# Attention inner loop: output accumulator moved to another PSUM bank and score products issued two query tiles ahead

A Trainium2 kernel in raw Bass, reviewed for correctness before it was run.

## The reference

~~~python
import math
import jax, jax.numpy as jnp
from jax import lax
import numpy as np
D_MODEL = 1024
BATCH = 1
SEQ = 1024
DEPTH = 2
CHUNK = 64
HEAD_DIM = 64
RMS_EPS = 1e-6
NEG_INF = -1e30
N_HEADS_A = (D_MODEL // 2) // HEAD_DIM
LEFT_CHUNKS_A = 8
REL_CLIP_A = 256
N_HEADS_B = (D_MODEL // 2) // HEAD_DIM
N_KV_B = max(1, N_HEADS_B // 4)
WINDOW_B = 128
BAND_B = WINDOW_B // CHUNK
T5_BUCKETS = 32
T5_MAX_DIST = 128
D_QA = N_HEADS_A * HEAD_DIM
D_QB = N_HEADS_B * HEAD_DIM
D_KVB = N_KV_B * HEAD_DIM
D_IN_AB = 3 * D_QA + D_QB + 2 * D_KVB
D_AB = D_QA + D_QB
SPLITS_AB = (D_QA, 2 * D_QA, 3 * D_QA, 3 * D_QA + D_QB, 3 * D_QA + D_QB + D_KVB)
GMLP_BLOCK = 128
C_GROUPS = 8
C_WIDTH = D_MODEL
D_FF_DENSE = ((8 * D_MODEL // 3 + 255) // 256) * 256
N_EXPERTS = 8
TOP_K = 2
D_FF_EXPERT = 7 * D_MODEL // 2
kernel_name = "hybrid_chunk_stream_encoder"
def rmsnorm(x, g):
    xf = x.astype(jnp.float32)
    y = xf * lax.rsqrt(jnp.mean(xf * xf, axis=-1, keepdims=True) + RMS_EPS)
    return (y * g.astype(jnp.float32)).astype(x.dtype)
def to_chunks(t):
    b, s, h, d = t.shape
    return t.reshape(b, s // CHUNK, CHUNK, h, d).transpose(0, 3, 1, 2, 4)
def chunk_band(t, n_left):
    b, h, nc, c, d = t.shape
    tp = jnp.pad(t, ((0, 0), (0, 0), (n_left, 0), (0, 0), (0, 0)))
    idx = jnp.arange(nc)[:, None] + jnp.arange(n_left + 1)[None, :]
    band = tp[:, :, idx]
    return band.reshape(b, h, nc, (n_left + 1) * c, d)
def band_valid(nc, n_left):
    ok = (jnp.arange(nc)[:, None] - n_left + jnp.arange(n_left + 1)[None, :]) >= 0
    return jnp.repeat(ok, CHUNK, axis=1)[:, None, :]
def band_rel(n_left):
    s = jnp.arange(CHUNK)[:, None]
    m = jnp.arange((n_left + 1) * CHUNK)[None, :]
    return (n_left * CHUNK + s - m).astype(jnp.int32)
def t5_bucket(rel):
    nb = T5_BUCKETS // 2
    ret = jnp.where(rel < 0, nb, 0)
    n = jnp.abs(rel)
    max_exact = nb // 2
    large = max_exact + (jnp.log(jnp.maximum(n, 1).astype(jnp.float32) / max_exact)
                         / math.log(T5_MAX_DIST / max_exact) * (nb - max_exact)).astype(jnp.int32)
    large = jnp.minimum(large, nb - 1)
    return ret + jnp.where(n < max_exact, n, large)
def chunk_rel_attention(q, k, v, rel_table):
    b, s, h, d = q.shape
    nc = s // CHUNK
    qc = to_chunks(q)
    kb = chunk_band(to_chunks(k), LEFT_CHUNKS_A)
    vb = chunk_band(to_chunks(v), LEFT_CHUNKS_A)
    logits = jnp.einsum('bhncd,bhnmd->bhncm', qc, kb,
                        preferred_element_type=jnp.float32) * (d ** -0.5)
    rel = jnp.clip(band_rel(LEFT_CHUNKS_A), -REL_CLIP_A, REL_CLIP_A) + REL_CLIP_A
    bias = rel_table.astype(jnp.float32)[:, rel]
    logits = jnp.where(band_valid(nc, LEFT_CHUNKS_A), logits + bias[:, None], NEG_INF)
    p = jax.nn.softmax(logits, axis=-1)
    o = jnp.einsum('bhncm,bhnmd->bhncd', p.astype(vb.dtype), vb)
    return o.transpose(0, 2, 3, 1, 4).reshape(b, s, h * d)
def swa_sink_attention(q, k, v, t5_table, sinks):
    b, s, hq, d = q.shape
    kv = k.shape[2]
    g = hq // kv
    nc = s // CHUNK
    qc = q.reshape(b, nc, CHUNK, kv, g, d).transpose(0, 3, 4, 1, 2, 5)
    kb = chunk_band(to_chunks(k), BAND_B - 1)
    vb = chunk_band(to_chunks(v), BAND_B - 1)
    logits = jnp.einsum('bkgncd,bknmd->bkgncm', qc, kb,
                        preferred_element_type=jnp.float32) * (d ** -0.5)
    bias = t5_table.astype(jnp.float32)[t5_bucket(band_rel(BAND_B - 1))]
    bias = bias.transpose(2, 0, 1).reshape(kv, g, 1, CHUNK, BAND_B * CHUNK)
    logits = jnp.where(band_valid(nc, BAND_B - 1), logits + bias, NEG_INF)
    sink = sinks.astype(jnp.float32).reshape(kv, g, 1, 1, 1)
    mx = jnp.maximum(jnp.max(logits, axis=-1, keepdims=True), sink)
    e = jnp.exp(logits - mx)
    p = e / (jnp.sum(e, axis=-1, keepdims=True) + jnp.exp(sink - mx))
    o = jnp.einsum('bkgncm,bknmd->bkgncd', p.astype(vb.dtype), vb)
    return o.transpose(0, 3, 4, 1, 2, 5).reshape(b, s, hq * d)
def mixer_ab(h, w_in, rel_table_a, sinks_b, w_out, t5_table):
    b, s, _ = h.shape
    proj = h @ w_in
    qa, ka, va, qb, kb, vb = jnp.split(proj, SPLITS_AB, axis=-1)
    ya = chunk_rel_attention(qa.reshape(b, s, N_HEADS_A, HEAD_DIM),
                             ka.reshape(b, s, N_HEADS_A, HEAD_DIM),
                             va.reshape(b, s, N_HEADS_A, HEAD_DIM), rel_table_a)
    yb = swa_sink_attention(qb.reshape(b, s, N_HEADS_B, HEAD_DIM),
                            kb.reshape(b, s, N_KV_B, HEAD_DIM),
                            vb.reshape(b, s, N_KV_B, HEAD_DIM), t5_table, sinks_b)
    return jnp.concatenate([ya, yb], axis=-1) @ w_out
def mixer_c(h, w_in, v_norm_g, w_spatial, b_spatial, w_out):
    b, s, _ = h.shape
    uv = jax.nn.gelu(h @ w_in)
    u, v = jnp.split(uv, 2, axis=-1)
    v = rmsnorm(v, v_norm_g)
    nblk = s // GMLP_BLOCK
    v = v.reshape(b, nblk, GMLP_BLOCK, C_GROUPS, C_WIDTH // C_GROUPS)
    cpos = jnp.arange(GMLP_BLOCK) // CHUNK
    mask = cpos[:, None] >= cpos[None, :]
    ws = jnp.where(mask[None], w_spatial, 0).astype(v.dtype)
    sv = jnp.einsum('gij,bnjgc->bnigc', ws, v) + b_spatial.T[None, None, :, :, None].astype(v.dtype)
    return (u * sv.reshape(b, s, C_WIDTH)) @ w_out
def dense_swiglu(h, w_gate, w_up, w_down):
    return (jax.nn.silu(h @ w_gate) * (h @ w_up)) @ w_down
def moe_swiglu(h, w_router, w_gate_e, w_up_e, w_down_e):
    b, s, d = h.shape
    xt = h.reshape(-1, d)
    logits = (xt @ w_router).astype(jnp.float32)
    top_val, top_idx = lax.top_k(logits, TOP_K)
    gates = jax.nn.softmax(top_val, axis=-1)
    flat_e = top_idx.reshape(-1)
    order = jnp.argsort(flat_e)
    tok = order // TOP_K
    sizes = jnp.bincount(flat_e, length=N_EXPERTS).astype(jnp.int32)
    xs = xt[tok]
    hg = lax.ragged_dot(xs, w_gate_e, sizes)
    hu = lax.ragged_dot(xs, w_up_e, sizes)
    ys = lax.ragged_dot(jax.nn.silu(hg) * hu, w_down_e, sizes)
    ys = ys * gates.reshape(-1)[order][:, None].astype(ys.dtype)
    out = jnp.zeros_like(xt).at[tok].add(ys)
    return out.reshape(b, s, d)
def setup_inputs(seed: int = 0) -> dict:
    key = jax.random.key(seed)
    ks = jax.random.split(key, 24)
    f32 = jnp.float32
    d = D_MODEL
    def nrm(k, shape, scale):
        return jax.random.normal(k, shape, f32) * scale
    def gain(k, n):
        return 1.0 + 0.02 * jax.random.normal(k, (n,), f32)
    return {
        "x": nrm(ks[0], (BATCH, SEQ, d), 1.0),
        "norm1_l0": gain(ks[1], d),
        "w_in_l0": nrm(ks[2], (d, D_IN_AB), d ** -0.5),
        "rel_bias_a_l0": nrm(ks[3], (N_HEADS_A, 2 * REL_CLIP_A + 1), 0.1),
        "sinks_b_l0": nrm(ks[4], (N_HEADS_B,), 0.5),
        "w_out_l0": nrm(ks[5], (D_AB, d), D_AB ** -0.5),
        "norm2_l0": gain(ks[6], d),
        "ffn_gate_l0": nrm(ks[7], (d, D_FF_DENSE), d ** -0.5),
        "ffn_up_l0": nrm(ks[8], (d, D_FF_DENSE), d ** -0.5),
        "ffn_down_l0": nrm(ks[9], (D_FF_DENSE, d), D_FF_DENSE ** -0.5),
        "norm1_l1": gain(ks[10], d),
        "w_in_l1": nrm(ks[11], (d, 2 * C_WIDTH), d ** -0.5),
        "v_norm_l1": gain(ks[12], C_WIDTH),
        "w_spatial_l1": nrm(ks[13], (C_GROUPS, GMLP_BLOCK, GMLP_BLOCK), GMLP_BLOCK ** -0.5),
        "b_spatial_l1": 1.0 + 0.1 * jax.random.normal(ks[14], (C_GROUPS, GMLP_BLOCK), f32),
        "w_out_l1": nrm(ks[15], (C_WIDTH, d), C_WIDTH ** -0.5),
        "norm2_l1": gain(ks[16], d),
        "router_l1": nrm(ks[17], (d, N_EXPERTS), d ** -0.5),
        "exp_gate_l1": nrm(ks[18], (N_EXPERTS, d, D_FF_EXPERT), d ** -0.5),
        "exp_up_l1": nrm(ks[19], (N_EXPERTS, d, D_FF_EXPERT), d ** -0.5),
        "exp_down_l1": nrm(ks[20], (N_EXPERTS, D_FF_EXPERT, d), D_FF_EXPERT ** -0.5),
        "t5_bias": nrm(ks[21], (T5_BUCKETS, N_HEADS_B), 0.1),
        "final_norm": gain(ks[22], d),
    }
def reference(x, norm1_l0, w_in_l0, rel_bias_a_l0, sinks_b_l0, w_out_l0, norm2_l0,
              ffn_gate_l0, ffn_up_l0, ffn_down_l0, norm1_l1, w_in_l1, v_norm_l1,
              w_spatial_l1, b_spatial_l1, w_out_l1, norm2_l1, router_l1, exp_gate_l1,
              exp_up_l1, exp_down_l1, t5_bias, final_norm):
    layer_params = [
        ((norm1_l0, w_in_l0, rel_bias_a_l0, sinks_b_l0, w_out_l0),
         (norm2_l0, ffn_gate_l0, ffn_up_l0, ffn_down_l0)),
        ((norm1_l1, w_in_l1, v_norm_l1, w_spatial_l1, b_spatial_l1, w_out_l1),
         (norm2_l1, router_l1, exp_gate_l1, exp_up_l1, exp_down_l1)),
    ]
    h = x
    for layer in range(DEPTH):
        mix_p, ffn_p = layer_params[layer]
        if layer % 2 == 0:
            g1, w_in, rel_a, sinks, w_out = mix_p
            h = h + mixer_ab(rmsnorm(h, g1), w_in, rel_a, sinks, w_out, t5_bias)
            g2, wg, wu, wd = ffn_p
            h = h + dense_swiglu(rmsnorm(h, g2), wg, wu, wd)
        else:
            g1, w_in, vg, ws, bs, w_out = mix_p
            h = h + mixer_c(rmsnorm(h, g1), w_in, vg, ws, bs, w_out)
            g2, wr, weg, weu, wed = ffn_p
            h = h + moe_swiglu(rmsnorm(h, g2), wr, weg, weu, wed)
    return rmsnorm(h, final_norm)
_drawn_inputs = setup_inputs
def setup_inputs(seed=0):
    import zlib
    import numpy as np
    out = dict(_drawn_inputs(seed))
    spreads = {}
    factors = {'norm1_l0': 4.27,
     'rel_bias_a_l0': 2.74,
     'sinks_b_l0': 8.0,
     'v_norm_l1': 49.698,
     'final_norm': 22.537,
     'norm2_l0': 8.0,
     'norm1_l1': 4.22,
     'b_spatial_l1': 3.507,
     'norm2_l1': 16.334,
     't5_bias': 3.315}
    for name, (base, spread) in spreads.items():
        noise = np.random.default_rng([zlib.crc32(name.encode()), seed]).standard_normal(out[name].shape)
        drawn = base * np.exp(spread * noise) if base else spread * noise
        out[name] = __import__('jax').numpy.asarray(drawn.astype(out[name].dtype))
    for name, factor in factors.items():
        out[name] = (out[name] * factor).astype(out[name].dtype)
    return out
~~~

## The kernel before

This version passed the check below.

Parts that the change does not touch are left out, as marked.

~~~python
from contextlib import ExitStack
import numpy as np
import concourse.bass as bass
from concourse import mybir
F32 = mybir.dt.float32
F32R = mybir.dt.float32r
U32 = mybir.dt.uint32
I32 = mybir.dt.int32
ALU = mybir.AluOpType
ACT = mybir.ActivationFunctionType
AX = mybir.AxisListType
P = 128
D = 1024
T = 1024
KD = D // P
HALF = T // 2
NT = T // P
CHUNK = 64
HD = 64
NEG = -1e30
EPS = 1e-6
LEFT_A, LEFT_B = 8, 1
TILES_A = (LEFT_A + 2) * CHUNK // P
TILES_B = 2
REL_CLIP = 256
PAIRS_A = PAIRS_B = 4
F_DENSE = 2816
F_EXP = 3584
NE = 8
NG = 8
CAP = 384
WIDTHS = (240, 256, 272, 288, 304, 336, CAP)
PIECES = -(-T // CAP)
NCAND = PIECES * NE
SLOTS = 2 * T + CAP
# ... lines 36 to 44 left out
EXT_A = P + TILES_A * P - 1
EXT_B = P + TILES_B * P - 1
def build(nc, io):
    ctx = ExitStack()
    with ctx:
        def sem(name):
            return ctx.enter_context(nc.semaphore(name))
        def sb(name, shape, dt=F32, scope=ctx):
            return scope.enter_context(nc.sbuf_tensor(name, shape, dt))
# ... lines 54 to 64 left out
        ps = ctx.enter_context(nc.psum_tensor("ps", [P, 8 * 512], F32))
# ... lines 66 to 85 left out
        t5s = sb("t5s", [32, 8], F32, s0)
        onehot = sb("onehot", [32, EXT_B], F32, s0)
        extB = sb("extB", [8, EXT_B], F32, s0)
        never = sb("never", [CHUNK, 8, P], F32, s0)
        s0.close()
        vv = sb("vv", [P, NT, D])
        s1 = ExitStack()
        xh, xl = (sb(n, [P, KD, T], F32R, s1) for n in ("xh", "xl"))
        yT = sb("yT", [P, KD, T], F32, s1)
        s1a = ExitStack()
        sq = sb("sq", [P, 2, HALF], F32, s1a)
        tb = sb("tb", [P, 2, HALF], F32, s1a)
        rs = sb("rs", [P, HALF], F32, s1a)
        rstd = sb("rstd", [P, HALF], F32, s1a)
        s1a.close()
        s1b = ExitStack()
        bias = sb("bias", [P, 2, TILES_A * P], F32, s1b)
        prob = sb("prob", [P, 2, 2, TILES_A * P], F32, s1b)
        pth = sb("pth", [P, 2, TILES_A * P], F32R, s1b)
        ptl = sb("ptl", [P, 2, TILES_A * P], F32R, s1b)
        stat = sb("stat", [P, 2, 8], F32, s1b)
        sinks = sb("sinks", [P, 8], F32, s1b)
        sinkp = sb("sinkp", [P, 2], F32, s1b)
        s1b.close()
        s1.close()
        s2 = ExitStack()
        st = sb("st", [P, 2, HALF], F32, s2)
        xdh, xdl = (sb(n, [P, KD, HALF], F32R, s2) for n in ("xdh", "xdl"))
        ah, al = (sb(n, [P, F_DENSE // P, HALF], F32R, s2) for n in ("ah", "al"))
        s2.close()
        s3 = ExitStack()
        sb("under_xh_xl_yT", [P, 3 * KD * T], F32, s3)
        vgain = sb("vgain", [P, D], F32, s3)
        vgh, vgl = (sb(n, [P, NT, P], F32R, s3) for n in ("vgh", "vgl"))
        ut = sb("ut", [P, T], F32, s3)
        wsh, wsl = (sb(n, [P, NG, P], F32R, s3) for n in ("wsh", "wsl"))
        bsp = sb("bsp", [P, NG, P], F32, s3)
        vstat = sb("vstat", [P, 5, NT], F32, s3)
        s3.close()
        s4 = ExitStack()
        sb("under_norm", [P, 3 * KD * T + 6 * HALF], F32, s4)
        rows = sb("rows", [P, 4, 512], F32, s4)
        rw = sb("rw", [P, KD * NE], F32, s4)
        rwh, rwl = (sb(n, [P, KD * NE], F32R, s4) for n in ("rwh", "rwl"))
        below = sb("below", [P, P], F32, s4)
        tokid = sb("tokid", [P, NT], U32, s4)
        iota8 = sb("iota8", [P, NT, NE], F32, s4)
        lg = sb("lg", [P, NT, NE], F32, s4)
        top8 = sb("top8", [P, NT, 8], F32, s4)
        topi = sb("topi", [P, NT, 8], U32, s4)
        topf = sb("topf", [P, NT, 2], F32, s4)
        pick = sb("pick", [P, 2, NT, NE], F32, s4)
        sent = sb("sent", [P, NT, NE], F32, s4)
        place0 = sb("place0", [P, 3, NE], F32, s4)
        before = sb("before", [P, NT + 1, NE], F32, s4)
        place = sb("place", [P, NT, NE], F32, s4)
        placed = sb("placed", [P, 2, NT, NE], F32, s4)
        slotf = sb("slotf", [P, 2, NT], F32, s4)
        gt = sb("gt", [P, 3, NT], F32, s4)
        zlist = sb("zlist", [P, SLOTS // P], U32, s4)
        cand = sb("cand", [1, 6, NCAND], F32, s4)
        icnt = sb("icnt", [1, NCAND + 1], F32, s4)
        eq = sb("eq", [1, NCAND + 1, NCAND], F32, s4)
        itf = sb("itf", [1, 3, NCAND + 1], F32, s4)
        s4.close()
        pk = sq[0:1].rearrange("p a c -> p (a c)")[:, 0:(NCAND + 1) * NCAND].rearrange("p (i c) -> p i c", c=NCAND)
        s5 = ExitStack()
        mst = sb("mst", [P, 2, CAP], F32, s5)
        exh, exl = (sb(n, [P, KD, CAP], F32R, s5) for n in ("exh", "exl"))
        mah, mal = (sb(n, [P, F_EXP // P, CAP], F32R, s5) for n in ("mah", "mal"))
        s5.close()
        s6 = ExitStack()
        fg = sb("fg", [P, D], F32, s6)
        y1, y2, hr, fo = (sb(n, [P, 2, D], F32, s6) for n in ("y1", "y2", "hr", "fo"))
        fstat = sb("fstat", [P, 3, NT], F32, s6)
        s6.close()
        h_d = nc.dram_tensor("h_d", [P, KD, T], F32)
        xrow_d = nc.dram_tensor("xrow_d", [T, D], F32)
        hrow_d = nc.dram_tensor("hrow_d", [T, D], F32)
        yrow_d = nc.dram_tensor("yrow_d", [SLOTS, D], F32)
        tok_d = nc.dram_tensor("tok_d", [SLOTS, 1], U32)
        extA_d = nc.dram_tensor("extA_d", [8, EXT_A], F32)
        extB_d = nc.dram_tensor("extB_d", [8, EXT_B], F32)
        tabA_d = nc.dram_tensor("tabA_d", [8, P, TILES_A * P], F32)
        tabB_d = nc.dram_tensor("tabB_d", [8, P, TILES_B * P], F32)
        raw = [sem(f"raw{j}") for j in range(4)]
        hi_done, lo_done = sem("hi_done"), sem("lo_done")
        unit_used = sem("unit_used")
        past = sem("past")
        cst = sem("cst"); setup_in = sem("setup_in"); ext_ready = sem("ext_ready")
        ext_st = sem("ext_st"); tab_ld = sem("tab_ld")
        tab_st = sem("tab_st"); t5_mm = sem("t5_mm"); gain_in = sem("gain_in")
        x_in = sem("x_in")
        n_sq, n_squ, n_rs, n_rstd = sem("n_sq"), sem("n_squ"), sem("n_rs"), sem("n_rstd")
        n_t, n_hi, n_lo = sem("n_t"), sem("n_hi"), sem("n_lo")
        bank_full, pj_hi, pj_lo = sem("bank_full"), sem("pj_hi"), sem("pj_lo")
        bias_in, sink_in, sink_cp = sem("bias_in"), sem("sink_in"), sem("sink_cp")
        sc, ttr, nmax, ex, es, st2, pn = (sem(n) for n in ("sc", "ttr", "nmax", "ex", "es", "st2", "pn"))
        tr, pt_hi, pt_lo, pv, y_a, y_d = (sem(n) for n in ("tr", "pt_hi", "pt_lo", "pv", "y_a", "y_d"))
        sp_hi, sp_lo, h_in, op_mm, op_add = (sem(n) for n in ("sp_hi", "sp_lo", "h_in", "op_mm", "op_add"))
        r_in, r_hi, r_lo, lg_mm, lg_cp, r_own, rk_mm = (sem(n) for n in ("r_in", "r_hi", "r_lo", "lg_mm", "lg_cp", "r_own", "rk_mm"))
        g_exp, r_cst, slots_ok, items_ok, tok_z, tok_st = (sem(n) for n in ("g_exp", "r_cst", "slots_ok", "items_ok", "tok_z", "tok_st"))
        tr_mm, row_cp, row_st = sem("tr_mm"), sem("row_cp"), [sem(f"row_st{b}") for b in range(4)]
        list_in, x_got, xt_mm, x_hi, x_lo = (sem(n) for n in ("list_in", "x_got", "xt_mm", "x_hi", "x_lo"))
        y_cp, yt_mm, yst_cp, y_st = (sem(n) for n in ("y_cp", "yt_mm", "yst_cp", "y_st"))
        f_in, f_norm, items_done, f_add, f_sq, f_root, f_own, r_own_p = (sem(n) for n in ("f_in", "f_norm", "items_done", "f_add", "f_sq", "f_root", "f_own", "r_own_p"))
        y_z = sem("y_z")
        f_got, f_out = ([sem(f"{n}{b}") for b in range(2)] for n in ("f_got", "f_out"))
        silu_done, mul_done, act_hi, act_lo, y_add = (sem(n) for n in ("silu_done", "mul_done", "act_hi", "act_lo", "y_add"))
        ws_in, ws_masked, ws_hi, ws_lo, g_in, h_st = (sem(n) for n in ("ws_in", "ws_masked", "ws_hi", "ws_lo", "g_in", "h_st"))
        v_gelu, v_sq, v_stat, v_norm, v_hi, v_lo = (sem(n) for n in ("v_gelu", "v_sq", "v_stat", "v_norm", "v_hi", "v_lo"))
        u_gelu, sv_mm, z_add, v_root = (sem(n) for n in ("u_gelu", "sv_mm", "z_add", "v_root")); tabw = sem("tabw")
        def load_units(sp, src, q, c):
            for j in (2 * c, 2 * c + 1):
                if not (isinstance(q, int) and q == 0):
                    sp.wait_ge(lo_done, 4 * q + j - 3)
                sp.dma_start(wraw[:, j], src[:, j - 2 * c]).then_inc(raw[j], 16)
        def hi_part(act, q, j):
            act.wait_ge(raw[j], 16 * q + 16)
            if not (isinstance(q, int) and q == 0):
                act.wait_ge(unit_used, 4 * q + j - 3)
            act.activation(wh[:, j], wraw[:, j], ACT.Copy).then_inc(hi_done, 1)
        def lo_part(dve, q, j):
            dve.wait_ge(hi_done, 4 * q + j + 1)
            dve.tensor_tensor(wl[:, j], wraw[:, j], wh[:, j].bitcast(F32),
                              ALU.subtract).then_inc(lo_done, 1)
        def product(pe, out, a_hi, a_lo, b_hi, b_lo, first, last):
            pe.matmul(out, a_hi, b_hi, start=first, stop=False)
            pe.matmul(out, a_hi, b_lo, start=False, stop=False)
            return pe.matmul(out, a_lo, b_hi, start=False, stop=last)
        def wtile(w, j, k):
            return w[:, j, k * P:(k + 1) * P]
        def norm_act(act, n, src, half, dst, whole=None):
            cols = slice(half * HALF, half * HALF + HALF)
            for k in range(KD):
                if 8 * n + k - 1 > 0:
                    act.wait_ge(n_squ, 8 * n + k - 1)
                act.activation(sq[:, k % 2], src[:, k, cols], ACT.Square).then_inc(n_sq, 1)
            act.wait_ge(n_squ, 8 * n + 8)
            act.activation(rs[:], bank(7), ACT.Sqrt, bias=epsc[:, 0:1], scale=1.0 / D).then_inc(n_rs, 1)
            for k in range(KD):
                act.wait_ge(n_t, 8 * n + k + 1)
                act.activation(dst(0, k), whole[:, k, cols] if whole else tb[:, k % 2], ACT.Copy).then_inc(n_hi, 1)
        def norm_dve(dve, n, src, half, g, dst, whole=None):
            cols = slice(half * HALF, half * HALF + HALF)
            dve.wait_ge(n_rs, n + 1)
            dve.reciprocal(rstd[:], rs[:]).then_inc(n_rstd, 1)
            dve.wait_ge(n_rstd, n + 1)
            def low(k):
                dve.wait_ge(n_hi, 8 * n + k + 1)
                dve.tensor_tensor(dst(1, k), whole[:, k, cols] if whole else tb[:, k % 2], dst(0, k).bitcast(F32), ALU.subtract).then_inc(n_lo, 1)
            for k in range(KD):
                if 8 * n + k - 1 > 0:
                    dve.wait_ge(n_lo, 8 * n + k - 1)
                dve.scalar_tensor_tensor(whole[:, k, cols] if whole else tb[:, k % 2], src[:, k, cols], gains[:, g, k:k + 1], rstd[:],
                                         ALU.mult, ALU.mult).then_inc(n_t, 1)
                if k >= 1:
                    low(k - 1)
            low(KD - 1)
        def norm_pe(pe, n):
            for k in range(KD):
                pe.wait_ge(n_sq, 8 * n + k + 1)
                pe.matmul(bank(7), ones[:], sq[:, k % 2], start=k == 0, stop=k == KD - 1).then_inc(n_squ, 1)
        def xdst(half):
            return lambda part, k: (xh, xl)[part][:, k, half * HALF:half * HALF + HALF]
        def proj_qk_pe(pe, q, j, b):
            pe.wait_ge(lo_done, 4 * q + j + 1)
            for half in range(2):
                c = slice(half * HALF, half * HALF + HALF)
                for k in range(KD):
                    mm = product(pe, bank(b + half), wtile(wh, j, k), wtile(wl, j, k), xh[:, k, c], xl[:, k, c],
                                 k == 0, k == KD - 1)
                mm.then_inc((bank_full, unit_used)[half], 1)
        def proj_v_pe(pe, q, j, b, units):
            pe.wait_ge(lo_done, 4 * q + j + units)
            for t in range(NT):
                o = bank(b + t // 4, P, P * (t % 4))
                c = slice(t * P, t * P + P)
                for k in range(KD):
                    mm = product(pe, o, xh[:, k, c], xl[:, k, c], wtile(wh, j, k), wtile(wl, j, k),
                                 k == 0, k == KD - 1)
                if t == 3:
                    mm.then_inc(bank_full, 1)
            mm.then_inc(unit_used, units)
        def evac_pairs(hi, lo, b):
            if len(hi.shape) == 3:
                return [(bank(b + g).rearrange("p (a c) -> p a c", c=P), hi[:, 4 * g:4 * g + 4], lo[:, 4 * g:4 * g + 4])
                        for g in range(2)]
            return [(bank(b + g), hi[:, g * HALF:g * HALF + HALF], lo[:, g * HALF:g * HALF + HALF]) for g in range(2)]
        def evac_act(act, m, used, hi, lo, b):
            for g, (src, h_, _) in enumerate(evac_pairs(hi, lo, b)):
                if g == 0:
                    act.wait_ge(bank_full, m + 1)
                else:
                    act.wait_ge(unit_used, used)
                act.activation(h_, src, ACT.Copy).then_inc(pj_hi, 1)
        def evac_dve(dve, e, hi, lo, b):
            for g, (src, h_, l_) in enumerate(evac_pairs(hi, lo, b)):
                dve.wait_ge(pj_hi, e + g + 1)
                dve.tensor_tensor(l_, src, h_.bitcast(F32), ALU.subtract).then_inc(pj_lo, 1)
        Y_OUT = bank(5, 256, 256)
        def tiles_of(t, n):
            return min(t + 1, n)
        def attend_pe(pe, p, e, n):
            def scores(t, h):
                nk = tiles_of(t, n)
                if t >= 1:
                    pe.wait_ge(ttr, 16 * p + 2 * t + h - 1)
                hp = slice(h * HD, h * HD + HD)
                tc = slice(t * P, t * P + P)
                k0 = (t + 1 - nk) * P
                for c0 in range(0, nk * P, 512):
                    w = min(512, nk * P - c0)
                    kc = slice(k0 + c0, k0 + c0 + w)
                    mm = product(pe, bank(2 * h, w, c0), qh[hp, tc], ql[hp, tc], kh[hp, kc], kl[hp, kc], True, True)
                mm.then_inc(sc, 1)
            pe.wait_ge(pj_lo, e)
            scores(0, 0)
            scores(0, 1)
            for t in range(NT):
                nk = tiles_of(t, n)
                if t + 1 < NT:
                    scores(t + 1, 0)
                    scores(t + 1, 1)
                if t >= 1:
                    pe.wait_ge(y_a, 8 * p + t)
                    pe.wait_ge(y_d, 8 * p + t)
                for h in range(2):
                    pe.wait_ge(pn, 16 * p + 2 * t + h + 1)
                    if t >= 1:
                        pe.wait_ge(pt_lo, 16 * p + 2 * t + h - 1)
                    for kk in range(nk):
                        mm = pe.transpose(bank(4 + 2 * h, P, P * kk), prob[:, t % 2, h, kk * P:kk * P + P], ident[:])
                    mm.then_inc(tr, 1)
                pe.wait_ge(pt_lo, 16 * p + 2 * t + 2)
                for kk in range(nk):
                    vt = t + 1 - nk + kk
                    mm = product(pe, Y_OUT, vh[:, vt], vl[:, vt], pth[:, :, kk * P:kk * P + P],
                                 ptl[:, :, kk * P:kk * P + P], kk == 0, kk == nk - 1)
                mm.then_inc(pv, 1)
            pe.wait_ge(ttr, 16 * p + 16)
            pe.wait_ge(pt_lo, 16 * p + 16)
            pe.wait_ge(y_a, 8 * p + 8)
            pe.wait_ge(y_d, 8 * p + 8)
        def attend_dve(dve, p, n, sink):
            def softmax_a(t, h):
                w = tiles_of(t, n) * P
                dve.wait_ge(sc, 16 * p + 2 * t + h + 1)
                if t == 0 and h == 0:
                    dve.wait_ge(bias_in, 16 * p + 16)
                    if sink:
                        dve.wait_ge(sink_cp, p - PAIRS_A + 1)
                if t >= 2:
                    dve.wait_ge(tr, 16 * p + 2 * t + h - 3)
                dve.sem_inc(past, 1)
                dve.tensor_tensor_reduce(prob[:, t % 2, h, 0:w], bank(2 * h, w), bias[:, h, (n * P - w):n * P],
                                         1.0 / 8, sinkp[:, h:h + 1] if sink else -3e38, ALU.add, ALU.max,
                                         stat[:, h, 0:1]).then_inc(ttr, 1)
                dve.wait_ge(ttr, 16 * p + 2 * t + h + 1)
                dve.tensor_scalar(stat[:, h, 1:2], stat[:, h, 0:1], -1.0, None, ALU.mult).then_inc(nmax, 1)
            def softmax_b(t, h):
                w = tiles_of(t, n) * P
                s = 16 * p + 2 * t + h
                dve.wait_ge(ex, s + 1)
                total = stat[:, h, 2:3]
                if sink:
                    dve.tensor_tensor(stat[:, h, 4:5], stat[:, h, 2:3], stat[:, h, 3:4], ALU.add).then_inc(es, 1)
                    dve.wait_ge(es, s - 16 * PAIRS_A + 1)
                    total = stat[:, h, 4:5]
                dve.reciprocal(stat[:, h, 5:6], total).then_inc(st2, 1)
                dve.wait_ge(st2, s + 1)
                dve.tensor_scalar(prob[:, t % 2, h, 0:w], prob[:, t % 2, h, 0:w], stat[:, h, 5:6], None,
                                  ALU.mult).then_inc(pn, 1)
            softmax_a(0, 0)
            softmax_a(0, 1)
            softmax_b(0, 0)
            softmax_b(0, 1)
            for t in range(NT):
                w = tiles_of(t, n) * P
                if t + 1 < NT:
                    softmax_a(t + 1, 0)
                    softmax_a(t + 1, 1)
                for h in range(2):
                    dve.wait_ge(pt_hi, 16 * p + 2 * t + h + 1)
                    dve.tensor_tensor(ptl[:, h, 0:w], bank(4 + 2 * h, w), pth[:, h, 0:w].bitcast(F32),
                                      ALU.subtract).then_inc(pt_lo, 1)
                if t + 1 < NT:
                    softmax_b(t + 1, 0)
                    softmax_b(t + 1, 1)
                dve.wait_ge(pv, 8 * p + t + 1)
                dve.tensor_copy(yT[HD:P, p, t * P:t * P + P], Y_OUT[HD:P, P:2 * P]).then_inc(y_d, 1)
        def attend_act(act, p, n, sink):
            if sink:
                act.activation(sinkp[:], sinks[:, bass.ds(2 * (p - PAIRS_A), 2)], ACT.Copy).then_inc(sink_cp, 1)
                act.wait_ge(sink_cp, p - PAIRS_A + 1)
            def exps(t, h):
                w = tiles_of(t, n) * P
                act.wait_ge(nmax, 16 * p + 2 * t + h + 1)
                if sink:
                    act.activation(stat[:, h, 3:4], sinkp[:, h:h + 1], ACT.Exp, bias=stat[:, h, 1:2])
                act.activation(prob[:, t % 2, h, 0:w], prob[:, t % 2, h, 0:w], ACT.Exp, bias=stat[:, h, 1:2],
                               accum_out=stat[:, h, 2:3]).then_inc(ex, 1)
            exps(0, 0)
            exps(0, 1)
            for t in range(NT):
                w = tiles_of(t, n) * P
                if t + 1 < NT:
                    exps(t + 1, 0)
                    exps(t + 1, 1)
                if t >= 1:
                    act.wait_ge(pv, 8 * p + t)
                for h in range(2):
                    act.wait_ge(tr, 16 * p + 2 * t + h + 1)
                    act.activation(pth[:, h, 0:w], bank(4 + 2 * h, w), ACT.Copy).then_inc(pt_hi, 1)
                act.wait_ge(pv, 8 * p + t + 1)
                act.activation(yT[0:HD, p, t * P:t * P + P], Y_OUT[0:HD, 0:P], ACT.Copy).then_inc(y_a, 1)
        def split_act(act, n):
            if n == 0:
                act.wait_ge(y_a, 64)
                act.wait_ge(y_d, 64)
            else:
                act.wait_ge(z_add, 32)
                act.wait_ge(unit_used, 4 * Q_OUT1)
            for k in range(KD):
                act.activation(xh[:, k], yT[:, k], ACT.Copy).then_inc(sp_hi, 1)
        def split_dve(dve, n):
            for k in range(KD):
                dve.wait_ge(sp_hi, 8 * n + k + 1)
                dve.tensor_tensor(xl[:, k], yT[:, k], xh[:, k].bitcast(F32), ALU.subtract).then_inc(sp_lo, 1)
        def out_proj_pe(pe, q0, n):
            with pe.Fori(0, 2) as i:
                for j in range(4):
                    proj_qk_pe(pe, i + q0, j, 2 * j)
                pe.wait_ge(op_add, 8 * i + (16 * n + 8))
        def out_proj_act(act, q0, n):
            with act.Fori(0, 2) as i:
                for j in range(4):
                    hi_part(act, i + (q0 + 1), j)
        def out_proj_dve(dve, q0, n):
            m0 = (M_OUT0, M_OUT1)[n]
            with dve.Fori(0, 2) as i:
                for j in range(4):
                    for half in range(2):
                        if half == 0:
                            dve.wait_ge(bank_full, 4 * i + (m0 + j + 1))
                        else:
                            dve.wait_ge(unit_used, 4 * i + (4 * q0 + j + 1))
                        o = hT[:, bass.ds(4 * i + j, 1), half * HALF:half * HALF + HALF].rearrange("p a t -> p (a t)")
                        dve.tensor_tensor(o, o, bank(2 * j + half), ALU.add).then_inc(op_add, 1)
                    lo_part(dve, i + (q0 + 1), j)
        def units(eng, q0, phi, n, body, first=0):
            full, rest = divmod(n, 4)
            if full:
                with eng.Fori(0, full) as i:
                    for r in range(4):
                        body(i + (q0 + (phi + r) // 4), (phi + r) % 4, 4 * i + (first + r))
            for r in range(4 * full, n):
                body(q0 + (phi + r) // 4, (phi + r) % 4, first + r)
        def gate_up_pe(pe, q0, phi, nf, n, xs, f0):
            def body(q, j, u):
                par, up = (j - phi) % 4 // 2, (j - phi) % 2
                pe.wait_ge(lo_done, 4 * q + j + 1)
                if up:
                    pe.wait_ge(mul_done, u + f0 + 1)
                else:
                    pe.wait_ge(silu_done, u + f0 + 1)
                for k in range(KD):
                    mm = product(pe, bank(2 * up + par, n), wtile(wh, j, k), wtile(wl, j, k),
                                 xs[0][:, k, 0:n], xs[1][:, k, 0:n], k == 0, k == KD - 1)
                mm.then_inc(unit_used, 1)
            tiles(pe, q0, phi, nf, body)
        def tiles(eng, q0, phi, nf, body):
            with eng.Fori(0, nf // 2) as i:
                for r in range(4):
                    body(i + (q0 + (phi + r) // 4), (phi + r) % 4, 2 * i + r // 2)
        def gate_up_act(act, q0, phi, nf, n, a_hi, f0, buf):
            def body(q, j, f):
                par, up = (j - phi) % 4 // 2, (j - phi) % 2
                if not up:
                    act.wait_ge(unit_used, 4 * q + j + 1)
                    act.wait_ge(act_lo, f + f0 + 1)
                    act.activation(buf[:, par, 0:n], bank(par, n), ACT.Silu).then_inc(silu_done, 1)
                hi_part(act, q + 1, j)
                if up:
                    act.wait_ge(mul_done, f + f0 + 3)
                    o = a_hi[:, bass.ds(f, 1), 0:n].rearrange("p a t -> p (a t)")
                    act.activation(o, buf[:, par, 0:n], ACT.Copy).then_inc(act_hi, 1)
            tiles(act, q0, phi, nf, body)
        def gate_up_dve(dve, q0, phi, nf, n, a_hi, a_lo, f0, buf):
            def body(q, j, f):
                par, up = (j - phi) % 4 // 2, (j - phi) % 2
                if up:
                    dve.wait_ge(silu_done, f + f0 + 3)
                    dve.wait_ge(unit_used, 4 * q + j + 1)
                    dve.tensor_tensor(buf[:, par, 0:n], buf[:, par, 0:n], bank(2 + par, n), ALU.mult).then_inc(mul_done, 1)
                lo_part(dve, q + 1, j)
                if up:
                    dve.wait_ge(act_hi, f + f0 + 1)
                    oh, ol = (a[:, bass.ds(f, 1), 0:n].rearrange("p a t -> p (a t)") for a in (a_hi, a_lo))
                    dve.tensor_tensor(ol, buf[:, par, 0:n], oh.bitcast(F32), ALU.subtract).then_inc(act_lo, 1)
            tiles(dve, q0, phi, nf, body)
        def down_pe(pe, q0, phi, nf, n, a_hi, a_lo, b):
            def body(q, j, u, first=False, last=False):
                pe.wait_ge(lo_done, 4 * q + j + 1)
                for ff in range(2):
                    rh, rl = (a[:, bass.ds(2 * u + ff, 1), 0:n].rearrange("p a t -> p (a t)") for a in (a_hi, a_lo))
                    for d in range(4):
                        c = slice(512 * ff + P * d, 512 * ff + P * d + P)
                        mm = product(pe, bank(b + d, n), wh[:, j, c], wl[:, j, c], rh, rl,
                                     first and ff == 0, last and ff == 1)
                mm.then_inc(unit_used, 1)
            nu = nf // 2
            body(q0, phi, 0, first=True)
            full = (nu - 2) // 4
            units(pe, q0 + (phi + 1) // 4, (phi + 1) % 4, 4 * full, body, first=1)
            for r in range(1 + 4 * full, nu):
                body(q0 + (phi + r) // 4, (phi + r) % 4, r, last=r == nu - 1)
        def feed_act(act, q0, phi, n):
            units(act, q0 + 1, phi, n, lambda q, j, u: hi_part(act, q, j))
        def feed_dve(dve, q0, phi, n):
            units(dve, q0 + 1, phi, n, lambda q, j, u: lo_part(dve, q, j))
        def at(u):
            return divmod(u, 4)
        NF_D = F_DENSE // P
        U_DENSE = 32
        PER_DENSE = 3 * NF_D
        Q_V = (U_DENSE + 2 * PER_DENSE) // 4
        Q_U, Q_OUT1, Q_MOE = Q_V + 2, Q_V + 4, Q_V + 6
        def dense_dst(part, k):
            return (xdh, xdl)[part][:, k]
        def dense_pe(pe):
            for half in range(2):
                u0 = U_DENSE + half * PER_DENSE
                norm_pe(pe, 2 + half)
                pe.wait_ge(n_lo, 8 * (3 + half))
# ... lines 521 to 657 left out
        R_GATE, R_SENT = 6, 7 + NT
# ... lines 659 to 814 left out
        NF_E = F_EXP // P
        TURNS_E = 3 * NF_E // 4
        QD0, QD1 = NF_E // 2, NF_E // 2 + NF_E // 8
        F0 = 2 * NF_D
        assert NF_E % 4 == 0 and (NF_E // 2) % 4 == 2
        def down_e(half):
            u = 2 * NF_E + half * (NF_E // 2)
# ... lines 822 to 934 left out
        QB = 4
        QO = 6
        E_B, M_B = 6 * PAIRS_A, 3 * PAIRS_A
# ... lines 938 to 1171 left out
_SHAPE = (1, T, D)
# ... lines 1173 to 1216 left out
def kernel(**inputs):
# ... lines 1218 to 1221 left out
    io = {n: nc.dram_tensor("in_" + n, v.shape, mybir.dt.from_np(v.dtype), kind="ExternalInput").ap() for n, v in arrays.items()}
    io["out"] = nc.dram_tensor("out", (T, D), F32, kind="ExternalOutput").ap()
# ... lines 1224 to 1227 left out
~~~

## The change

The change lets the tensor engine run further ahead in the attention of each head pair. The PV accumulator `Y_OUT` moves out of the bank shared with the transposed probabilities and into the unused upper half of bank 1. Transposes therefore no longer wait for the previous output to be evacuated. Scores for tile t+2 are issued between the transposes and the PV product of tile t, which fills the time the tensor engine would spend waiting for the hi/lo split, and the `y_a`/`y_d` waits move to where bank 1 is next written.

~~~diff
--- before.py
+++ after.py
@@ -282,16 +282,19 @@
         def evac_dve(dve, e, hi, lo, b):
             for g, (src, h_, l_) in enumerate(evac_pairs(hi, lo, b)):
                 dve.wait_ge(pj_hi, e + g + 1)
                 dve.tensor_tensor(l_, src, h_.bitcast(F32), ALU.subtract).then_inc(pj_lo, 1)
-        Y_OUT = bank(5, 256, 256)
+        Y_OUT = bank(1, 256, 256)
         def tiles_of(t, n):
             return min(t + 1, n)
         def attend_pe(pe, p, e, n):
             def scores(t, h):
                 nk = tiles_of(t, n)
                 if t >= 1:
                     pe.wait_ge(ttr, 16 * p + 2 * t + h - 1)
+                if t >= 3 and h == 0:
+                    pe.wait_ge(y_a, 8 * p + t - 2)
+                    pe.wait_ge(y_d, 8 * p + t - 2)
                 hp = slice(h * HD, h * HD + HD)
                 tc = slice(t * P, t * P + P)
                 k0 = (t + 1 - nk) * P
                 for c0 in range(0, nk * P, 512):
@@ -299,25 +302,26 @@
                     kc = slice(k0 + c0, k0 + c0 + w)
                     mm = product(pe, bank(2 * h, w, c0), qh[hp, tc], ql[hp, tc], kh[hp, kc], kl[hp, kc], True, True)
                 mm.then_inc(sc, 1)
             pe.wait_ge(pj_lo, e)
-            scores(0, 0)
-            scores(0, 1)
+            for t in range(2):
+                scores(t, 0)
+                scores(t, 1)
             for t in range(NT):
                 nk = tiles_of(t, n)
-                if t + 1 < NT:
-                    scores(t + 1, 0)
-                    scores(t + 1, 1)
-                if t >= 1:
-                    pe.wait_ge(y_a, 8 * p + t)
-                    pe.wait_ge(y_d, 8 * p + t)
                 for h in range(2):
                     pe.wait_ge(pn, 16 * p + 2 * t + h + 1)
                     if t >= 1:
                         pe.wait_ge(pt_lo, 16 * p + 2 * t + h - 1)
                     for kk in range(nk):
                         mm = pe.transpose(bank(4 + 2 * h, P, P * kk), prob[:, t % 2, h, kk * P:kk * P + P], ident[:])
                     mm.then_inc(tr, 1)
+                if t + 2 < NT:
+                    scores(t + 2, 0)
+                    scores(t + 2, 1)
+                elif t >= 1:
+                    pe.wait_ge(y_a, 8 * p + t)
+                    pe.wait_ge(y_d, 8 * p + t)
                 pe.wait_ge(pt_lo, 16 * p + 2 * t + 2)
                 for kk in range(nk):
                     vt = t + 1 - nk + kk
                     mm = product(pe, Y_OUT, vh[:, vt], vl[:, vt], pth[:, :, kk * P:kk * P + P],
~~~

## The check

The check is the build for the chip, then a run in the instruction-level simulator with its race detector on. The run must end, and the outputs must be finite and agree with the reference within bounds. The ways it can end:

A. it passes
B. a data race: two accesses to the same memory (SBUF, PSUM or DRAM) that nothing orders, a PSUM bank conflict among them
C. a semaphore race: a wait that different increments can meet, or an increment or clear that is not ordered with a wait and can change what the wait sees
D. deadlock or hang: instructions wait on each other for ever, whether the build finds the cycle, the simulator stops, or the run times out
E. NaN or inf turns up in an output or on the way
F. wrong values: finite, but they differ from the reference by more than the check allows
G. a read of memory that was never written or still holds another tile's data, or an access out of bounds
H. the build refuses the kernel: no space, an operand or instruction that the hardware rules do not allow, or a check of the builder such as low-precision accumulation
I. the chip stops the program with an error

## The review, before the run

**Bank map.** Pairs A have `TILES_A = 5`, so from t = 4 the score width is 640. `bank(2 * h, w, c0)` with h = 0 then covers bank 0 and columns 0–127 of bank 1. `Y_OUT = bank(1, 256, 256)` is columns 256–511 of the same bank 1. Transposes use banks 4–5 and 6–7. Pairs B are at most 256 wide and never put scores in bank 1.

**PE writes against Y_OUT reads: safe.** `scores(t+2, 0)` runs in iteration t and waits for `y_a` and `y_d` at `8p + t`, so outputs 0..t-1 have left. For t = 6 and 7 the `elif` makes the same wait. At t = 0 there is no earlier PV in the pair, and the previous pair ends by waiting for `8 * p + 8`.

**PE writes against score reads: safe.** `scores(t+2, h)` waits for ttr `16p + 2t + 3 + h`, which is `softmax_a(t+1, h)`. DVE reaches `softmax_a(t+2, 0)` only after its wait for `pv` of tile t, so PV(t) does not overlap that read. At t = 6, the `pt_lo` wait follows `softmax_a(7, *)` on DVE.

**Transposes: safe.** They need `pn` and the `pt_lo` of tile t-1, and `Y_OUT` no longer lies in their banks. `pth`/`ptl` reuse is still held by ACT's `pv` wait.

**Written bits: safe.** Score groups and the PV group do not interleave on PE. A PV `start` clears bits in bank 1 but leaves the score data. `proj_v_pe` already packs several groups into one bank in the same way.

**Deadlock: none found.** In iteration t, PE needs `softmax_a(t+1)`. That needs scores issued in iteration t-1, transposes of t-1 and PV(t-1), all earlier in PE order. The `y_a`/`y_d` waits need only PV(t-1). Semaphore totals per pair are unchanged: 16 for `sc`, `ttr`, `tr` and `pt_lo`, and 8 for `pv`, `y_a` and `y_d`.

**ScalarE against VectorE in bank 1: not closed.** After PV(t-1), both engines pass `pv >= 8p + t`. ACT runs `act.activation(yT[0:HD, ...], Y_OUT[0:HD, 0:P], ...)`, reading bank 1 on partitions 0–63. DVE copies partitions 64–127, a different pair of quadrants, which is fine.

DVE then goes straight to `softmax_a(t+1, 0)`. Its `tensor_tensor_reduce` reads `bank(2 * h, w)` on all 128 partitions, and for t+1 = 4..7 that includes bank 1.

Its waits are `sc` for scores(t+1, 0), issued before PV(t-1), and `tr` for transposes of t-1, also earlier. The `ex` and `pt_hi` waits passed before it are for ACT instructions ahead of the `y_a` copy. Nothing on DVE waits for `y_a`; only PE does within the attention loop.

With t = 4, ACT's read of output 3 and DVE's read of scores(5, 0) are unordered on bank 1, quadrants 0 and 1. The columns are disjoint and both are reads. The Trainium skill's "PSUM — Partial Sum Buffer" page says a ScalarE read against a VectorE read in one bank and quadrant still collides, at disjoint columns too.

The old layout avoided this. Scores were alone in banks 0–3, which ACT did not read during attention. In bank 5, `pt_hi` of tile t came after `y_d` of t-1 through PE's wait, and `ptl` followed `pt_hi`.

In time the gap is narrow. The DVE copy and ACT copy are of similar length, and the reduce streams 512 columns of bank 0 before reaching bank 1. A detector that works by ordering would report it; one that counts only pairs with a write would not.

**Shapes, numerics, uninitialised reads: unchanged.** The same products and the same diagonal blocks of `Y_OUT` are used.

The place that deserves the least trust is the wide `softmax_a(t+1, 0)` read beside ACT's evacuation of `Y_OUT`.

A 36%, B 55%, C 2%, D 3%, E 0.5%, F 1.5%, G 1%, H 0.5%, I 0.5%.
Forecast: B.

## The result

The version failed with a data race.

~~~text
PsumBankConflict: PSUM bank conflict (core 0): DVE READ(ps) and the earlier Activation READ(ps) both use PSUM bank 1, partitions 0-31, and nothing orders them: the earlier instruction is Activation instruction #65 and engine DVE is only synchronized with Activation instructions through #64. Two engines may not access one 2048-byte PSUM bank within the same 32-partition quadrant at the same time, reads included and whether or not their bytes overlap (here partitions 0-63 on Activation and 0-127 on DVE): the bank is one single-ported RAM per partition and the hardware does not arbitrate. On trn2 the NEFF runs to completion and NRT reports TRAINIUM_NC_ERROR_TYPE_PSUM_COLLISION (NRT_EXEC_COMPLETED_WITH_ERR, code 1004), a colliding read can return corrupted data and a colliding Activation or DVE write is mostly dropped; measured for every pairing of a PE write, an Activation read or write and a DVE read or write in one block, clean across quadrants and across banks. Order the two with a semaphore wait, or put them on different banks. (neuron-cc's scheduler fences such pairs, in a pass concourse does not run; Tile serializes the accesses to each PSUM bank.)
Prior Instruction I-11194 : ACT Activation out=[dt.float32@yT_set:R[Activation_tmp_11192][[8192, 64], [1, 128]]] in=[dt.float32@ps_set+768:[[4096, 64], [1, 128]], 0, 1, 0] func=ActivationFunctionType.Copy  update:S[y_a]++1
Current Instruction I-15143 : DVE TENSOR_TENSOR_REDUCE_ADD_MAX out=[dt.float32@prob_set:[[2560, 128], [1, 640]], dt.float32@stat_set:[[16, 128], [1, 1]]] in=[dt.float32@ps_set:[[4096, 128], [1, 640]], dt.float32@bias_set:[[1280, 128], [1, 640]], -300000000000000000000000000000000000000, 0.125] isa_opcode=174 verify=True op_name=TENSOR_TENSOR_REDUCE_ADD_MAX rd1_en=True subdim=0 shape=CustomDveShape.TTSS imm2=0.0 row=1 perf_max=0 stateful=False 
~~~

## The repair

A later version passed the same check. Against the failing version:

~~~diff
--- before.py
+++ after.py
@@ -335,18 +335,20 @@
             def softmax_a(t, h):
                 w = tiles_of(t, n) * P
                 dve.wait_ge(sc, 16 * p + 2 * t + h + 1)
                 if t == 0 and h == 0:
                     dve.wait_ge(bias_in, 16 * p + 16)
                     if sink:
                         dve.wait_ge(sink_cp, p - PAIRS_A + 1)
                 if t >= 2:
                     dve.wait_ge(tr, 16 * p + 2 * t + h - 3)
+                    if h == 0:
+                        dve.wait_ge(y_a, 8 * p + t - 1)
                 dve.sem_inc(past, 1)
                 dve.tensor_tensor_reduce(prob[:, t % 2, h, 0:w], bank(2 * h, w), bias[:, h, (n * P - w):n * P],
                                          1.0 / 8, sinkp[:, h:h + 1] if sink else -3e38, ALU.add, ALU.max,
                                          stat[:, h, 0:1]).then_inc(ttr, 1)
                 dve.wait_ge(ttr, 16 * p + 2 * t + h + 1)
                 dve.tensor_scalar(stat[:, h, 1:2], stat[:, h, 0:1], -1.0, None, ALU.mult).then_inc(nmax, 1)
             def softmax_b(t, h):
                 w = tiles_of(t, n) * P
                 s = 16 * p + 2 * t + h
~~~

## Why

**The fault.** The change moves the PV accumulator with `Y_OUT = bank(1, 256, 256)`. Bank 1 also holds the tail of wide score rows for h = 0. `TILES_A = 5`, so `tiles_of(t, n) * P` is 640 for t = 4..7, and `bank(2 * h, w)` then spans bank 0 and columns 0–127 of bank 1.

This gives bank 1 two readers on two engines:
- ScalarE copies `Y_OUT[0:HD, 0:P]` on partitions 0–63.
- VectorE's `tensor_tensor_reduce` reads all 128 partitions.

The columns are disjoint, but the bank and quadrants 0 and 1 are shared.

**The message against the code.** The prior instruction reads `ps_set+768`, which is 512 + 256, the start of `Y_OUT`, on 64 partitions, and it increments `y_a`. The current one reads 640 columns from offset 0 with the seed -3e38. That makes it `softmax_a(t, 0)` of a pair without sinks, with t from 4 to 7. Its output starts at offset 0 of `prob`, so `t % 2` is 0 and t is 4 or 6. Which of those two tiles fired is not settled by that offset.

**Why nothing orders them.** Before `softmax_a(t, 0)`, VectorE has these links to ScalarE:
- Through `sc`: `scores(t, 0)` waits for `y_a` at `8 * p + t - 2`, which covers outputs 0..t-3.
- Through `tr` at `16 * p + 2 * t + h - 3`: transposes of tile t-2, issued before PV of t-2.
- Through the `ex` waits of `softmax_b(t-1, *)`: in ScalarE's code those exponentials precede the split of tile t-2.
- Through `pt_hi`: the `pth` copy of tile t-2, h = 1.
- Through `pv` of tile t-2: this releases ScalarE's output copy and VectorE's own copy together.

The newest ScalarE instruction VectorE has seen is therefore that `pth` copy. The next activation in ScalarE's code is the `y_a` copy of output t-2. This agrees with "synchronized with Activation instructions through #64" and the conflict on #65. In code order the first exposed pair is output 2 against `softmax_a(4, 0)`.

In the old layout VectorE read scores from banks 0–3, while ScalarE's attention reads of PSUM were in banks 4–7. The shared bank 5 was ordered by PE's `y_d` wait and by `pt_hi`.

**The repair.** These lines add the missing edge:

`if h == 0:`
`dve.wait_ge(y_a, 8 * p + t - 1)`

The count covers outputs 0..t-2, one more than VectorE inherited through `sc`. `y_a` is attached to the copy itself, so the wait follows the completed read.

The next ScalarE read, of output t-1, is already held back. It needs PV(t-1), which needs `pt_lo` of t-1, which VectorE produces after `softmax_a(t, *)`. So the two readers are ordered on both sides.

This cures the conflict rather than silencing the check: the overlap itself is no longer possible. It adds no cycle, since ScalarE's copy of output t-2 needs only `pv` of t-2, which VectorE has already waited for.

The h == 0 restriction is enough because h = 1 scores sit in banks 2–3. At t = 2 and 3, and in pairs B, the row stays within one bank, so the wait is not needed there. The shown diff holds no unrelated line.

The wait could not simply be raised inside `scores`. PE issues `scores(t, 0)` before PV(t-2), so waiting there for output t-2 would block PE in front of the product that makes it (by code order, not run).

The evidence does not say how close in time the two reads were, nor what the repair costs in time.

## On a chip

It could do harm: the Trainium skill's "PSUM — Partial Sum Buffer" page reports that ScalarE and VectorE reads overlapping in one bank and quadrant raise a collision error even at disjoint columns, and that the readers mostly get wrong data. The tool message says the same, but whether these two reads would overlap in time on a chip is not shown.

## The review in hindsight

The review forecast B and named the pair of instructions the tool reported. The deciding step was to treat ScalarE and VectorE as rivals in bank 1 after the PE hazards were closed, and to list every wait in front of the wide reduce: "Nothing on DVE waits for `y_a`; only PE does within the attention loop." Checking that the `ex` and `pt_hi` waits stand ahead of the `y_a` copy in ScalarE's order completed the argument.

The worked example, "With t = 4, ACT's read of output 3 and DVE's read of scores(5, 0)", is a real unordered pair but not the earliest. One trip sooner, `softmax_a(4, 0)` is already 640 wide and meets output 2.

The large share left for A rested on doubt whether the detector counts two reads as a conflict. The skill page quoted in the review already treats such a pair as a collision on the chip, and the message says "reads included".

## What to carry to other kernels

When an accumulator moves into the free columns of another PSUM bank, list every engine that touches that bank, per 32-partition quadrant, and order each cross-engine pair, two reads included. Use the widest trip of the loop, since an operand that starts in the bank before may spill into this one only on later tiles. A wait held by the tensor engine protects another reader only up to the count it carried when the data was issued; issuing work further ahead can make that count older, so recount it from the reader's side.
